# A change to a kernel

A Trainium2 kernel in raw Bass. Each change is traced through the code before it is run; then its result is given, and at the end why.

## The inputs

From the reference program:

~~~python
D_MODEL = 1024
BATCH = 1
SEQ = 256
DEPTH = 2
N_MIXERS = 2
HEAD_DIM = 64
MEM_LEN = 256
MEM_HEADS = 4
MIX_HEADS = D_MODEL // HEAD_DIM - MEM_HEADS
SWA_Q_HEADS = MIX_HEADS
SWA_KV_HEADS = MIX_HEADS // 4
WINDOW = 128
BLOCK = 128
DIFF_HEADS = MIX_HEADS // 2
DIFF_V_DIM = 2 * HEAD_DIM
N_EXPERTS = 64
TOP_K = 8
N_GROUPS = 8
TOPK_GROUPS = 4
EXPERT_HIDDEN = D_MODEL // 4
SHARED_HIDDEN = D_MODEL // 4
ROUTED_SCALE = 2.5
MOE_BLOCK = 256
DN_ALPHA = (2.0 * DEPTH) ** 0.25
DN_BETA = (8.0 * DEPTH) ** -0.25
LN_EPS = 1e-5
NEG = -1e30
kernel_name = 'hybrid_swa_sink_diffattn_memxattn_moe_deepnorm'
_drawn_inputs = setup_inputs
def setup_inputs(seed: int = 0) -> dict:
    key = jax.random.key(seed)
    ks = jax.random.split(key, 24)
    D = D_MODEL
    n_a = (DEPTH + 1) // 2
    n_b = DEPTH // 2
    sd = D ** -0.5
    nrm = lambda k, shape, scale: jax.random.normal(k, shape, jnp.float32) * scale
    qa, kva = SWA_Q_HEADS * HEAD_DIM, SWA_KV_HEADS * HEAD_DIM
    qb, vb = DIFF_HEADS * 2 * HEAD_DIM, DIFF_HEADS * DIFF_V_DIM
    mq = MEM_HEADS * HEAD_DIM
    w_in_a = jnp.concatenate([nrm(ks[0], (n_a, D, qa + kva), sd),
                              nrm(ks[1], (n_a, D, kva), sd * DN_BETA),
                              nrm(ks[2], (n_a, D, mq), sd)], axis=-1)
    w_in_b = jnp.concatenate([nrm(ks[3], (n_b, D, 2 * qb), sd),
                              nrm(ks[4], (n_b, D, vb), sd * DN_BETA),
                              nrm(ks[5], (n_b, D, mq), sd)], axis=-1)
    w_mem_kv = jnp.concatenate([nrm(ks[6], (DEPTH, D, mq), sd),
                                nrm(ks[7], (DEPTH, D, mq), sd * DN_BETA)], axis=-1)
    return {
        'x': nrm(ks[8], (BATCH, SEQ, D), 1.0),
        'mem': nrm(ks[9], (BATCH, MEM_LEN, D), 1.0),
        'w_in_a': w_in_a,
        'sinks': nrm(ks[10], (n_a, SWA_Q_HEADS), 0.5),
        'w_in_b': w_in_b,
        'lambda_qk': nrm(ks[11], (n_b, 4, HEAD_DIM), 0.1),
        'subln_g': 1.0 + nrm(ks[12], (n_b, DIFF_V_DIM), 0.02),
        'w_mem_kv': w_mem_kv,
        'w_out': nrm(ks[13], (DEPTH, D, D), sd * DN_BETA),
        'ln_g': 1.0 + nrm(ks[14], (DEPTH, 2, D), 0.02),
        'ln_b': nrm(ks[15], (DEPTH, 2, D), 0.02),
        'w_router': nrm(ks[16], (DEPTH, D, N_EXPERTS), sd),
        'router_bias': nrm(ks[17], (DEPTH, N_EXPERTS), 0.01),
        'w_gate': nrm(ks[18], (DEPTH, N_EXPERTS, D, EXPERT_HIDDEN), sd),
        'w_up': nrm(ks[19], (DEPTH, N_EXPERTS, D, EXPERT_HIDDEN), sd),
        'w_down': nrm(ks[20], (DEPTH, N_EXPERTS, EXPERT_HIDDEN, D), EXPERT_HIDDEN ** -0.5 * DN_BETA),
        'w_shared_gate': nrm(ks[21], (DEPTH, D, SHARED_HIDDEN), sd),
        'w_shared_up': nrm(ks[22], (DEPTH, D, SHARED_HIDDEN), sd),
        'w_shared_down': nrm(ks[23], (DEPTH, SHARED_HIDDEN, D), SHARED_HIDDEN ** -0.5 * DN_BETA),
    }
def setup_inputs(seed=0):
    import zlib
    import numpy as np
    out = dict(_drawn_inputs(seed))
    spreads = {}
    factors = {'sinks': 2.99, 'subln_g': 3.894}
    for name, (base, spread) in spreads.items():
        noise = np.random.default_rng([zlib.crc32(name.encode()), seed]).standard_normal(out[name].shape)
        drawn = base * np.exp(spread * noise) if base else spread * noise
        out[name] = __import__('jax').numpy.asarray(drawn.astype(out[name].dtype))
    for name, factor in factors.items():
        out[name] = (out[name] * factor).astype(out[name].dtype)
    return out
~~~

## The kernel

This version passes the check below. Parts that the changes do not touch are left out, as marked.

~~~python
import math
from contextlib import ExitStack
import numpy as np
import concourse.bass as bass
from concourse import mybir
F32 = mybir.dt.float32
BF16 = mybir.dt.bfloat16
F32R = mybir.dt.float32r
I32 = mybir.dt.int32
ALU = mybir.AluOpType
ACT = mybir.ActivationFunctionType
AX_X = mybir.AxisListType.X
P = 128
D = 1024
# ... lines 15 to 17 left out
DEPTH = 2
# ... lines 19 to 22 left out
NE = 64
NGROUP = 8
PER_GROUP = NE // NGROUP
TOPK_GROUPS = 4
HID = D // 4
# ... lines 28 to 31 left out
WINDOW = 128
KV_COLS = 2 * KV_HEADS * HD
KT = D // P
TT = SEQ // P
FT = HID // P
SLOTS = 64
TILE_SLOTS = SLOTS // TT
NO_SLOT = 1.0e6
RING = 4
PAIRS = NE // 2
UNROLL = RING // 2
MATRIX = KT * HID
REGION = 6
# ... lines 45 to 50 stand in the diff
RES_OCTET = RES_PAIR // OCT_PAIRS
HEADS_EARLY, HEADS_LATE = slice(0, 10), slice(10, 12)
MASKED = -1.0e32
BIG = 1.0e30
NBUF = 4
BATCH = 4
# ... lines 57 to 66 left out
def build_trunk(nc, x_in, xT_in, memT_in, w_in_a, sinks, w_in_b, lambda_qk, subln_g, w_mem_kv, w_out, ln_g, ln_b,
# ... lines 68 to 111 left out
    with ExitStack() as ctx:
        def sb(name, shape, dt=F32):
            return ctx.enter_context(nc.sbuf_tensor(name, shape, dt))
        named = {}
        def sem(name):
            if name not in named:
                named[name] = ctx.enter_context(nc.semaphore(name))
            return named[name]
# ... lines 120 to 126 left out
        work_at = nc.sbuf_base
# ... lines 128 to 130 left out
        def over(name, shape, at, dt=F32):
            return nc.alloc_sbuf_tensor_at(name, shape, dt, offset=at)
# ... lines 133 to 139 left out
        heads = over("heads", [P, TT, 768], xhalf_at + 8192)
        xg = work[:, 0:4096].rearrange("p (k s) -> p k s", k=KT)
# ... lines 142 to 152 stand in the diff
        scratch = acc[:].rearrange("p t n -> p (t n)")
        score = [scratch[:, i * 257:(i + 1) * 257] for i in range(NBUF)]
        prob = [scratch[:, 1028 + i * 257:1028 + (i + 1) * 257] for i in range(3)] + [work[:, 8192:8449]]
        soft = [over(f"soft{i}", [P, 256], xhalf_at + 1024 * i) for i in range(3)] + [work[:, 8450:8706]]
# ... lines 157 to 161 left out
        ident_bf = sb("ident_bf", [P, P], BF16)
        ones = sb("ones", [P, P], BF16)
# ... lines 164 to 170 stand in the diff
        slots_in_tile = slot_no[:].rearrange("p (t s) -> p t s", s=TILE_SLOTS)
        lower = sb("lower", [P, NGROUP, NGROUP])
        sinkrow = sb("sinkrow", [P, MIX_HEADS])
        biasrow = sb("biasrow", [P, DEPTH, NE])
        lamrow = over("lamrow", [P, 4, HD], xhalf_at + 6144)
        sublnrow = over("sublnrow", [P, 2 * HD], xhalf_at + 7168)
        lamv = sb("lamv", [P, 8])
# ... lines 178 to 189 left out
        hsT = route[:].rearrange("p (f i) t e -> p f (i t e)", f=FT)
        top2 = sb("top2", [P, TT, NGROUP, 8])
        gsc = sb("gsc", [P, TT, NGROUP])
# ... lines 193 to 206 stand in the diff
        cmax = sb("cmax", [P, 1])
# ... lines 208 to 210 left out
        banks = [ctx.enter_context(nc.psum_tensor(f"bank{i}", [P, 512], F32)) for i in range(8)]
        yb = banks[0:2]
        sums = banks[4:8]
        up_bank, gate_bank = banks[2], banks[3]
        gather_bank = (0, 1, 2, 0, 1, 2, 0, 2)
        first_gather_bank = (0, 2, 1, 3, 0, 1, 2, 0)
        yend_bank = (yb[1][:, 0:256], gate_bank[:, 0:256])
# ... lines 218 to 224 left out
        def item_loads(it):
            l, name = it
            at = place_of[it]
# ... lines 228 to 248 left out
        def matrices(first, n=1):
# ... lines 250 to 320 left out
        def by_column(row):
            return row.rearrange("p (m k) -> p k m", k=KT)
        def by_chunk(row):
# ... lines 324 to 330 stand in the diff
        def _(sp):
# ... lines 332 to 335 left out
            def load_part(it, part):
                dst, src = item_loads(it)[part]
                sp.dma_start(dst, src).then_inc(sem(f"landed_{it[1]}_{part}"), 16)
# ... lines 339 to 393 left out
            def last_up(l, units):
                sp.wait_ge(sem(f"hidden_{l}"), units)
                dst = matrices(matrix_at(1, 0, 1), 2).rearrange("p (e k n) -> p e k n", e=2, k=KT)
                src = w_up[l, PAIRS - 1].rearrange("p e (k n) -> p e k n", k=KT)
                for half in range(2):
                    ks = slice(half * KT // 2, (half + 1) * KT // 2)
                    sp.dma_start(dst[:, :, ks, :], src[:, :, ks, :]).then_inc(sem(f"up_landed{UNROLL + half}_{l}"), 16)
# ... lines 401 to 408 stand in the diff
                sp.sem_inc(sem(f"up_landed0_{l}"), 16)
                expert(l, 1, 0, 1)
            def load_up_apart(l):
                sp.dma_start(up_apart, by_k(w_up[l, 0, :, 0, :])).then_inc(sem(f"up_apart_{l}"), 16)
# ... lines 413 to 415 left out
            rows = [[(biasrow[:], router_bias.rearrange("(o a) b -> o a b", o=1).broadcast_to([P, DEPTH, NE])),
# ... lines 417 to 421 left out
            def load_rows(l):
                for dst, src in rows[l]:
                    sp.dma_start(dst, src).then_inc(sem("rows"), 16)
            def load_norm(n, extra):
                sp.wait_ge(sem(f"hidden_{n // 2}"), extra * PAIRS + (RES_PAIR + 1))
# ... lines 427 to 431 left out
            for l in range(DEPTH):
                for it in pre[l]:
                    if it[1] in before_it[l]:
                        used(sp, (l, before_it[l][it[1]]))
                    elif l > 0:
                        of_pair = 0 if place_of[it] >= REGION else 1
                        sp.wait_ge(sem(f"down_done_{l - 1}"), extra * NE + (NE - RING + 2 * of_pair + 2))
# ... lines 439 to 448 left out
                    if it == (0, "out0"):
                        load_rows(0)
                        for i, w in enumerate((ln_g, ln_b)):
                            sp.dma_start(lnrow[:, i, :], w[0, 0:1, :].broadcast_to([P, D])).then_inc(sem("lnrow0"), 16)
                        load_x()
                        pair(0, 0, 0, 2)
                    if it == (1, "in2"):
# ... lines 456 to 462 stand in the diff
                        for e in range(2):
# ... lines 464 to 540 left out
                with sp.If(extra > 0):
                    with sp.Fori(0, extra) as r:
# ... lines 543 to 546 left out
                            sp.sem_inc(sem(f"down_rest{e}_{l}"), 16)
# ... lines 548 to 553 stand in the diff
                            reload_down(l, before + UNROLL * i, i - 1, 1)
# ... lines 555 to 568 left out
            def store(t, cols):
                sp.dma_start(out[0, t * P:(t + 1) * P, cols], x[:, t, cols]).then_inc(sem("out"), 16)
# ... lines 571 to 579 left out
        def _(pool):
            made = sem("const")
            n = 0
            def step(ins):
                nonlocal n
                n += 1
                ins.then_inc(made, 1)
                pool.wait_ge(made, n)
            step(pool.memset(ident[:], 0.0))
            step(pool.affine_select(out=ident[:], in_=ident[:], compare_op=ALU.not_equal, fill=1.0, base=0,
                                    pattern=[[-1, P]], channel_multiplier=1))
            step(pool.tensor_copy(ident_bf[:], ident[:]))
            step(pool.memset(ones[:], 1.0))
            step(pool.affine_select(out=before[:], in_=ones[:], compare_op=ALU.is_gt, fill=0.0, base=0,
                                    pattern=[[1, P]], channel_multiplier=-1))
# ... lines 595 to 598 left out
            step(pool.affine_select(out=negdist[:], in_=negdist[:], compare_op=ALU.is_ge, fill=MASKED, base=P,
                                    pattern=[[-1, 2 * P]], channel_multiplier=1))
            step(pool.affine_select(out=negdist[:], in_=negdist[:], compare_op=ALU.is_ge, fill=MASKED,
                                    base=WINDOW - 1 - P, pattern=[[1, 2 * P]], channel_multiplier=-1))
# ... lines 603 to 612 stand in the diff
            step(pool.memset(eps[:], LN_EPS))
            assert n == CONSTS
            for l in range(DEPTH):
                base = 0 if l == 0 else len(jobs[0])
# ... lines 617 to 659 left out
        def _(pe):
# ... lines 661 to 675 left out
            def product(dst, pairs):
                for n, (a, b) in enumerate(pairs):
                    last = pe.matmul(dst, a, b, start=(n == 0), stop=(n == len(pairs) - 1))
                return last
# ... lines 680 to 683 left out
            for l in range(DEPTH):
# ... lines 685 to 872 left out
                        pe.wait_ge(sem("turned"), pbase + first_product(l, j))
# ... lines 874 to 883 left out
                    pe.wait_ge(sem("turned"), m0 + len(pair))
# ... lines 885 to 979 left out
                pe.wait_ge(sem("rows"), ROWS[l] * 16)
# ... lines 981 to 996 left out
                pe.wait_ge(sem("const"), CONSTS)
# ... lines 998 to 1003 left out
                product(bank[:, TT * NE:2 * TT * NE], [(ones[:], both)]).then_inc(sem("group"), 1)
# ... lines 1005 to 1007 left out
                def s_(name):
                    return sem(f"{name}_{l}")
                def chunk_out(O, c):
                    pe.wait_ge(s_(("xg_act", "xg_dve")[c % 2]), 4 * O + c // 2 + 2)
                def gather(O, backs, bank_of_chunk=gather_bank):
                    pe.wait_ge(s_("hot8_ready"), O + 1)
                    for k in range(KT):
                        earlier = [c for c in range(k) if bank_of_chunk[c] == bank_of_chunk[k]]
                        if earlier:
                            chunk_out(O, earlier[-1])
                        if backs is None and k == 0:
                            pe.wait_ge(sem(f"shared_silu_{l}"), TT)
                        if backs is None and k == 2:
                            pe.wait_ge(sem(f"shared_h_{l}"), TT)
                        if k == 2 and backs is not None:
                            pe.wait_ge(s_("hT_ready"), backs)
                        if k == 1 and backs is not None:
                            pe.wait_ge(s_("back_ready"), backs + 1)
                            pe.wait_ge(s_("gcol_ready"), backs + 1)
                        for t in range(TT):
# ... lines 1028 to 1044 stand in the diff
                    b = j % 2
                    pe.wait_ge(s_(f"gate_landed{2 * b}"), rs * 16 + 16)
# ... lines 1047 to 1061 left out
                def up(U, j, rs, kept, r, place, by_halves=False):
                    b = j % 2
                    pe.wait_ge(s_("hT_ready"), U + 1)
                    pe.wait_ge(s_(f"up_landed{2 * b}"), rs * 16 + 16)
                    if not by_halves:
                        pe.wait_ge(s_(f"up_landed{2 * b + 1}"), rs * 16 + 16)
                    for e in range(2):
                        if kept:
                            pe.wait_ge(s_(f"kept_1{e}"), 16)
                    w = [up_view(b, e) for e in range(2)]
# ... lines 1072 to 1078 stand in the diff
                            pe.wait_ge(s_(f"up_landed{2 * b + 1}"), rs * 16 + 16)
                        for e in range(2):
                            last = pe.matmul(up_bank[slots_of(e), 0:HID], xg[:, k, slots_of(2 * j + e)], w[e][:, k, :],
                                             start=(k == 0), stop=(k == KT - 1))
                    last.then_inc(s_("hidden"), 1)
                def turn_h(U):
                    pe.wait_ge(s_("h_ready"), U + 1)
# ... lines 1086 to 1097 stand in the diff
                            w.append(resident_view(2, e))
                        else:
                            w.append(down_view(b, e))
                    pe.wait_ge(s_("hT_ready"), U + 2)
                    for half in range(2):
                        if half == 0:
                            pe.wait_ge(s_("xg_act"), 4 * gathers + 1)
                        else:
                            pe.wait_ge(s_("xg_dve"), 4 * gathers + 1)
                            pe.wait_ge(s_("back_ready"), turned + 1)
                            pe.wait_ge(s_("gcol_ready"), turned + 1)
# ... lines 1109 to 1126 stand in the diff
                    for e in range(2):
                        pe.wait_ge(s_(f"down_landed{2 * b + e}"), r * (STEPS * 16) + STEPS * 16)
                        w.append(down_view(b, e))
                    pe.wait_ge(s_("hT_ready"), U + 2)
                    for part, (dst, cols) in enumerate([(yb[0][:], slice(0, 512)), (yend_bank[0], slice(512, 768)),
# ... lines 1132 to 1134 left out
                                pe.wait_ge(s_(f"down_rest{e}"), r * 16 + 16)
# ... lines 1136 to 1171 stand in the diff
                    for q in ((), (0,), (1, 2), (3,))[shared or 0]:
# ... lines 1173 to 1189 stand in the diff
                    for j in range(OCT_PAIRS):
                        unit(r, RES_OCTET, j, shared=j, kept=(j == 0), kept_before=(j == 1))
                    with pe.Fori(RES_OCTET + 1, OCTETS - 1) as o:
                        for j in range(OCT_PAIRS):
                            unit(r, o, j)
# ... lines 1195 to 1201 stand in the diff
                    scatter_end(1).then_inc(s_("rounded"), 1)
                for n in (2, 0, 3, 1):
# ... lines 1204 to 1209 stand in the diff
            src = bank_at(G[0, f"k{n}"])
# ... lines 1211 to 1218 left out
        def _(act):
# ... lines 1220 to 1223 left out
            def copy(dst, src):
                return act.activation(dst, src, ACT.Copy)
            def scaled(dst, src):
                return act.activation(dst, src, ACT.Copy, scale=SCALE)
            for it, part in (((0, "in1"), 0), ((0, "in1"), 1), ((0, "in0"), 0), ((0, "in0"), 1)):
                dst, src = item_loads(it)[part]
# ... lines 1230 to 1233 left out
            for l in range(DEPTH):
# ... lines 1235 to 1290 left out
                        .then_inc(sem("turned"), 1)
# ... lines 1292 to 1342 left out
                act.activation(rsc[:], bank_of(g, TT, NE), ACT.Exp, scale=-1.0).then_inc(read, 1)
# ... lines 1344 to 1346 left out
                def shared_out(t, r):
                    act.wait_ge(sem(f"shared_turned_{l}"), r * TT + (t + 1))
                    copy(hsT[:, :, t * P:(t + 1) * P], shared_hT.rearrange("p (f s) -> p f s", f=FT)).then_inc(sem(f"shared_hT_{l}"), 1)
                def s_(name):
                    return sem(f"{name}_{l}")
                def silu(U):
                    act.wait_ge(s_("gated"), U + 1)
                    act.activation(sg, gate_bank[:, 0:HID], ACT.Silu).then_inc(s_("silu"), 1)
# ... lines 1355 to 1396 stand in the diff
                act.sem_inc(s_("shared_hT"), 1)
                act.wait_ge(s_("routed"), 1)
# ... lines 1399 to 1407 stand in the diff
                    for j in range(OCT_PAIRS):
                        unit(r, RES_OCTET, j, shared=j)
# ... lines 1410 to 1416 left out
                act.activation(passed, x[:, 1, :], ACT.Copy, scale=-1.0 / D, accum_out=mv[:, 1, 0:1]).then_inc(sem("mean_less"), 1)
                norm_std(2 * l + 1, 0)
                act.wait_ge(sem("mean_less"), l + 1)
                act.activation(passed, x[:, 1, :], ACT.Square, bias=mv[:, 1, 0:1], accum_out=mv[:, 1, 1:2]).then_inc(sem("stats"), 1)
                act.wait_ge(sem("stats"), TT * (2 * l + 1) + 2)
                act.activation(std[:, 1, :], mv[:, 1, 1:2], ACT.Sqrt, scale=1.0 / D, bias=eps[:]).then_inc(sem("std"), 1)
        @block.vector
        def _(dve):
# ... lines 1425 to 1431 left out
            def copy(dst, src):
                return dve.tensor_copy(dst, src)
# ... lines 1434 to 1455 left out
            for l in range(DEPTH):
# ... lines 1457 to 1492 left out
                    dve.wait_ge(sem("rows"), ROWS[1] * 16)
# ... lines 1494 to 1591 left out
                dve.wait_ge(sem("rows"), ROWS[l] * 16)
# ... lines 1593 to 1628 left out
                def s_(name):
                    return sem(f"{name}_{l}")
                def equal(dst, slots, e, n, r):
                    dve.wait_ge(s_("slots_set"), r + 1)
                    shape = [P, TT, n, slots.shape[-1]]
# ... lines 1634 to 1642 stand in the diff
                dve.wait_ge(sem("chosen"), l + 1)
                shared_hidden(0)
                g = G[l, "rank"]
# ... lines 1646 to 1668 left out
                dve.tensor_tensor(gp[2], gate[:], gp[1], ALU.subtract).then_inc(s_("gates_set"), 1)
                one_hot(0, 0, 0, 0)
                def gathered(O, bank_of_chunk=gather_bank):
# ... lines 1672 to 1730 stand in the diff
                    last_octet = True
                    for j in range(OCT_PAIRS):
                        unit(r, OCTETS - 1, j, last=(j == OCT_PAIRS - 1))
# ... lines 1734 to 1777 left out
~~~

## The check

Each version is built for the chip and then run in the instruction-level simulator with its race detector on. The run must end, and the outputs must be finite and agree with the reference within bounds. A version can fail by a data race, a semaphore race, a deadlock, NaN or inf, wrong values, a read of memory that it has not written, or a refusal by the build. The simulator fills memory that was never written with NaN and refuses most reads of bytes that still belong to an earlier tile. The race detector takes semaphore waits and drains, with what follows from them, as order. Queue order serves between TensorE's matmuls and transposes, except in the row-tile case below; on another engine it does not order a compute instruction's write after an earlier compute instruction's read, whatever the distance. It also counts as data races, when nothing orders them, two engines on one PSUM bank and 32-partition quadrant, reads included; two matmuls from different row tiles of one tiling mode into one bank and quadrant; and two Pool instructions in which different Q7 cores both read or both write the same 16 partitions, the cores being counted from each operand's start partition. A wait on an engine's compute instruction covers its earlier compute instructions. Most reads of SBUF or PSUM bytes last written under another tensor's name are refused, padding included.

## Change 1, to the kernel above

~~~diff
--- before.py
+++ after.py
@@ -45,6 +45,8 @@
 STEPS = PAIRS // UNROLL
 OCTET = 8
 OCT_PAIRS = OCTET // 2
+QUAD = 4
+QUADS = NE // QUAD
 OCTETS = NE // OCTET
 RES_PAIR = 16
 RES_STEP = RES_PAIR // UNROLL
@@ -142,11 +144,10 @@
         hidrow = work[:, 4096:4352]
         hT = [work[:, c:c + 256].rearrange("p (f s) -> p f s", f=FT) for c in (4352, 4864)]
         sg = work[:, 4608:4864]
-        yhalf = over("yhalf", [P, 2, D], work_at + 4 * 5120, F32R)
         yend = [work[:, 5120 + c:5120 + c + 256] for c in (512, 768)]
         hot8 = over("hot8", [P, TT, OCTET * TILE_SLOTS], work_at + 4 * 7168, F32R)
-        back = [over(f"back{i}", [P, P], work_at + 4 * (8192 + P * i), F32R) for i in range(OCT_PAIRS)]
-        hot_tile = [over(f"hot_tile{i}", [P, TT, 2 * TILE_SLOTS], work_at + 4 * (8704 + 64 * i), BF16) for i in range(2)]
+        back = [over(f"back{i}", [P, TT, P], work_at + 4 * (8192 + TT * P * i), F32R) for i in range(OCT_PAIRS // 2)]
+        hot_tile = [over(f"hot_tile{i}", [P, TT, QUAD * TILE_SLOTS], work_at + 4 * (8704 + P * i), BF16) for i in range(2)]
         sgs = work[:, 3584:4096].rearrange("p (t n) -> p t n", t=TT)
         hsrow = work[:, 7680:8192].rearrange("p (t n) -> p t n", t=TT)
         shared_wd = acc[:]
@@ -164,7 +165,9 @@
         zeros = sb("zeros", [P, 512], BF16)
         before = sb("before", [P, P], BF16)
         negdist = over("negdist", [P, 2 * P], xhalf_at + 3072)
+        apart_at = nc.sbuf_base
         apart = sb("apart", [P, FT, D])
+        yhalf = [over(f"yhalf{t}", [P, 2, D], at, F32R) for t, at in enumerate((work_at + 4 * 5120, apart_at))]
         up_apart = work[:, 5120:7168].rearrange("p (k n) -> p k n", k=KT)
         iota0 = sb("iota0", [P, TT * TILE_SLOTS])
         slot_no = sb("slot_no", [P, TT * TILE_SLOTS])
@@ -193,14 +196,15 @@
         cmp1 = sb("cmp1", [P, TT, NGROUP, NGROUP])
         cmp2 = sb("cmp2", [P, TT, NGROUP, NGROUP])
         grank = sb("grank", [P, TT, NGROUP])
-        gmask = sb("gmask", [P, TT, NGROUP])
+        gmask = gsc
         goff = sb("goff", [P, TT, NGROUP])
         top8 = sb("top8", [P, TT, 8])
         chosen = sb("chosen", [P, TT, NE], BF16)
         gparts = sb("gparts", [P, TT, NE, 3], BF16)
         gcol = sb("gcol", [P, OCT_PAIRS])
-        own_block = sb("own_block", [P, 2 * TT, 3])
-        slot_parts = sb("slot_parts", [P, 2 * TT, 3])
+        own_block = sb("own_block", [P, TT, QUAD, 3])
+        slot_parts = cmp1[:].rearrange("p t g h -> p t (g h)")[:, :, 0:QUAD * 3]
+        gend = lamv[:, 5:6]
         gsum = sb("gsum", [P, TT])
         grec = sb("grec", [P, TT])
         rank = sb("rank", [P, TT, NE])
@@ -324,7 +328,7 @@
             return row.rearrange("p (k m) -> p k m", k=KT)
         block = ctx.enter_context(nc.Block())
         IDENT = 2
-        CONSTS = 15
+        CONSTS = 19
         ROWS = (2, 5)
         WARM = 9
         @block.sync
@@ -401,8 +405,9 @@
             def reload(l, units, i, b, kept=False):
                 reload_gate(l, units, i, b, kept)
                 reload_up(l, units, i, b, kept)
-            def next_down(l):
-                sp.dma_start(apart[:], w_down[l, 1, :, 1, :].rearrange("p (f n) -> p f n", f=FT)).then_inc(sem("down_apart"), 16)
+            def load_down_apart(l):
+                sp.dma_start(apart[:], w_down[l, 1, :, 1, :].rearrange("p (f n) -> p f n", f=FT)).then_inc(sem(f"up_apart_{l}"), 16)
+            def next_down_rest(l):
                 sp.sem_inc(sem(f"down_landed{RING - 1}_{l}"), 16)
                 expert(l, 1, RING - 1, 2)
             def next_up(l):
@@ -456,7 +461,8 @@
                         used(sp, (1, "in3"))
                         next_up(1)
                     if it == (l, ("shared", "out1")[l]):
-                        next_down(l)
+                        load_down_apart(l)
+                        next_down_rest(l)
                     if it == (l, ("out1", "shared")[l]):
                         expert(l, 0, 2, 1)
                     if it[1] == ("out0", "in2")[l]:
@@ -548,6 +554,7 @@
                         reload(l, before + 2, 0, 1)
                         reload_down(l, before + 1, 0, 0)
                         sp.wait_ge(sem(f"rounded_{l}"), r + 1)
+                        load_down_apart(l)
                         load_up_apart(l)
                         with sp.Fori(1, RES_STEP) as i:
                             reload(l, before + UNROLL * i + 1, i, 0)
@@ -603,10 +610,13 @@
             step(pool.iota(iota0[:], pattern=[[0, TT], [1, TILE_SLOTS]], base=1,
                            channel_multiplier=0, allow_small_or_imprecise_dtypes=True))
             step(pool.memset(own_block[:], 1.0))
-            step(pool.affine_select(out=own_block[:], in_=own_block[:], compare_op=ALU.is_ge, fill=0.0, base=0,
-                                    pattern=[[-TILE_SLOTS, 2 * TT], [0, 3]], channel_multiplier=1))
-            step(pool.affine_select(out=own_block[:], in_=own_block[:], compare_op=ALU.is_ge, fill=0.0, base=TILE_SLOTS - 1,
-                                    pattern=[[TILE_SLOTS, 2 * TT], [0, 3]], channel_multiplier=-1))
+            for first, block in ((0, own_block[:, 0]), (QUAD // 2, own_block[:, 1, 0:2]), (0, own_block[:, 1, 2:4])):
+                wide = block.shape[1]
+                row = first * TILE_SLOTS
+                step(pool.affine_select(out=block, in_=block, compare_op=ALU.is_ge, fill=0.0, base=-row,
+                                        pattern=[[-TILE_SLOTS, wide], [0, 3]], channel_multiplier=1))
+                step(pool.affine_select(out=block, in_=block, compare_op=ALU.is_ge, fill=0.0, base=row + TILE_SLOTS - 1,
+                                        pattern=[[TILE_SLOTS, wide], [0, 3]], channel_multiplier=-1))
             step(pool.memset(lower[:], 1.0))
             step(pool.affine_select(out=lower[:], in_=lower[:], compare_op=ALU.is_gt, fill=0.0, base=0,
                                     pattern=[[1, NGROUP], [-1, NGROUP]], channel_multiplier=0))
@@ -1028,17 +1038,21 @@
                             last = product(banks[bank_of_chunk[k]][:, t * 256:(t + 1) * 256],
                                            [(xhalf[:, part, t, k * P:(k + 1) * P], hot8[:, t, :]) for part in range(2)])
                         last.then_inc(s_("gathered"), 1)
-                def turn_back(U, e, b):
-                    pe.wait_ge(s_("hot_ready"), U + 1)
-                    pe.wait_ge(s_("back_ready"), U + 1)
-                    pe.wait_ge(s_("gcol_ready"), U + 1)
-                    hots = hot_tile[b][:].rearrange("p t s -> p (t s)")
-                    product(banks[1][:, 128:140], [(hots, gparts[:, :, bass.ds(e, 2), :].rearrange("p t e i -> p t (e i)"))])
-                    pe.transpose(banks[1][:, 0:64].bitcast(BF16), hots, ident_bf[:]).then_inc(s_("hot_used"), 1)
+                def turn_back(Q, e, q):
+                    pe.wait_ge(s_("hot_ready"), Q + 1)
+                    pe.wait_ge(s_("back_ready"), Q + 1)
+                    pe.wait_ge(s_("gcol_ready"), Q + 1)
+                    for t in range(TT):
+                        hots = hot_tile[q][:, t, :]
+                        product(banks[1][:, P + 12 * t:P + 12 * t + 12],
+                                [(hots, gparts[:, t, bass.ds(e, QUAD), :].rearrange("p e i -> p (e i)"))])
+                        last = pe.transpose(banks[1][:, 64 * t:64 * t + 64].bitcast(BF16), hots, ident_bf[:])
+                    last.then_inc(s_("hot_used"), 1)
                 def slots_of(e, t=None):
                     first, n = (e * SLOTS, SLOTS) if t is None else (e * SLOTS + t * TILE_SLOTS, TILE_SLOTS)
                     return slice(first, first + n)
-                def rows_of(t, e=None):
+                def rows_of(odd, t, e=None):
+                    t = t ^ odd
                     first, n = (t * 2 * TILE_SLOTS, 2 * TILE_SLOTS) if e is None else ((2 * t + e) * TILE_SLOTS, TILE_SLOTS)
                     return slice(first, first + n)
                 def gate(U, O, j, rs, kept, first):
@@ -1072,7 +1086,7 @@
                     if kept:
                         w = [resident_view(1, e) for e in range(2)]
                     if place == 0:
-                        pe.wait_ge(s_("up_apart"), r * 16 + 16)
+                        pe.wait_ge(s_("up_apart"), r * 32 + 32)
                         w[0] = up_apart
                     for k in range(KT):
                         if by_halves and k == KT // 2:
@@ -1086,12 +1100,12 @@
                     for f in range(FT):
                         last = pe.transpose(hT_bank[:, f * P:(f + 1) * P], hidrow[:, f:HID:FT], ident[:])
                     last.then_inc(s_("h_turned"), 1)
-                def down(U, b, rs, gathers, turned, kept, is_apart):
+                def down(U, b, rs, gathers, turned, kept, is_apart, r):
                     w = []
                     for e in range(2):
                         pe.wait_ge(s_(f"down_landed{2 * b + e}"), rs * 16 + 16)
                         if is_apart and e == 1:
-                            pe.wait_ge(sem("down_apart"), (l + 1) * 16)
+                            pe.wait_ge(s_("up_apart"), r * 32 + 32)
                             w.append(apart)
                         elif kept and kept_down(l, e):
                             pe.wait_ge(s_(f"kept_2{e}"), 16)
@@ -1109,18 +1123,20 @@
                         for f in range(FT):
                             for t in range(TT):
                                 for e in range(2):
-                                    last = pe.matmul(yb[half][rows_of(t, e), :], hT[b][:, f, slots_of(e, t)],
+                                    last = pe.matmul(yb[half][rows_of(b, t, e), :], hT[b][:, f, slots_of(e, t)],
                                                      w[e][:, f, half * 512:half * 512 + 512], start=(f == 0), stop=(f == FT - 1))
                         last.then_inc(s_("down_done"), 1)
-                def scatter_half(half, b):
+                def scatter_half(half, q, odd, place_of_tile):
                     for n in range(2):
                         for t in range(TT):
-                            pe.matmul(sums[2 * t + half][:], back[b][rows_of(t), :],
-                                      yhalf[rows_of(t), n, half * 512:half * 512 + 512], start=False, stop=False)
+                            rows = rows_of(odd, t)
+                            pe.matmul(sums[2 * t + half][:], back[q][rows, t, :],
+                                      yhalf[place_of_tile[t]][rows, n, half * 512:half * 512 + 512], start=False, stop=False)
                 def scatter_end(i):
                     for t in range(TT):
-                        last = pe.matmul(sums[2 * t + 1][:, i * 256:(i + 1) * 256], back[OCT_PAIRS - 1][rows_of(t), :].bitcast(F32),
-                                         yend[i][rows_of(t), :], start=False, stop=False)
+                        rows = rows_of(1, t)
+                        last = pe.matmul(sums[2 * t + 1][:, i * 256:(i + 1) * 256], back[1][rows, t, :].bitcast(F32),
+                                         yend[i][rows, :], start=False, stop=False)
                     return last
                 def down_last(r, U, b):
                     w = []
@@ -1136,36 +1152,47 @@
                         for f in range(FT):
                             for t in range(TT):
                                 for e in range(2):
-                                    last = pe.matmul(dst[rows_of(t, e), :], hT[b][:, f, slots_of(e, t)], w[e][:, f, cols],
+                                    last = pe.matmul(dst[rows_of(b, t, e), :], hT[b][:, f, slots_of(e, t)], w[e][:, f, cols],
                                                      start=(f == 0), stop=(f == FT - 1))
                         if part == 1:
                             last.then_inc(s_("end_ready"), 1)
                         else:
                             last.then_inc(s_("down_done"), 1)
-                def scatter(U, b):
+                def scatter(U, q, odd, place_of_tile):
                     pe.wait_ge(s_("y_parted"), 2 * U + 2)
                     for half in range(2):
-                        scatter_half(half, b)
-                def unit(r, o, j, place=3, last=False, kept=False, kept_before=False, shared=None):
+                        scatter_half(half, q, odd, place_of_tile)
+                def scatter_quad(U, q):
+                    pe.wait_ge(s_("y_parted"), 2 * U + 2)
+                    for half in range(2):
+                        for t in range(TT):
+                            for n in range(2):
+                                pe.matmul(sums[2 * t + half][:], back[q][:, t, :], yhalf[t][:, n, half * 512:half * 512 + 512],
+                                          start=False, stop=False)
+                def unit(r, o, j, place=3, last=False, kept=False, kept_before=False, shared=None, early=False):
                     O = r * OCTETS + o
                     U = O * OCT_PAIRS + j
                     b = j % 2
                     rs = 2 * O + j // 2
+                    turned = 2 * O + (1, 2, 2, 3)[j]
                     if shared in (1, 2):
                         pe.wait_ge(sem(f"shared_hT_{l}"), r * TT + (shared + 1))
                     gate(U, O, j, rs, kept, place == 0)
                     if last:
-                        scatter(U - 2, j - 2)
-                        down(U - 1, 1 - b, 2 * O + (j - 1) // 2, O + 1, U + 1, False, False)
+                        scatter_quad(U - 2, 0)
+                        down(U - 1, 1 - b, 2 * O + (j - 1) // 2, O + 1, 2 * O + 2, False, False, r)
                         up(U, j, rs, kept, r, place, by_halves=True)
-                        scatter(U - 1, j - 1)
+                        scatter(U - 1, 1, 0, (0, 1))
                         turn_h(U)
                         down_last(r, U, b)
                         return
                     up(U, j, rs, kept, r, place)
-                    if place > 1:
-                        scatter(U - 2, (j - 2) % OCT_PAIRS)
-                    turn_back(U + 1, OCTET * o + 2 * j + 2, 1 - b)
+                    if place in (2, 3) and early:
+                        scatter(U - 2, 0, b, (0, 0))
+                    elif b == 1 and not early:
+                        scatter_quad(U - 2, 1 - j // 2)
+                    if b == 1:
+                        turn_back(2 * O + j // 2 + 1, OCTET * o + 2 * j + 2, 1 - j // 2)
                     turn_h(U)
                     if shared in (0, 1):
                         shared_turn(shared, r)
@@ -1173,17 +1200,17 @@
                         shared_down(q, r)
                     ahead = j == OCT_PAIRS - 1
                     if ahead:
-                        gather(O + 1, U + 2)
+                        gather(O + 1, turned)
                     if place > 0:
-                        down(U - 1, 1 - b, 2 * O + (j - 1) // 2, O + 1 + ahead, U + 2, kept_before, place == 2)
+                        down(U - 1, 1 - b, 2 * O + (j - 1) // 2, O + 1 + ahead, turned, kept_before, place == 2, r)
                 pe.wait_ge(sem("xlo"), TT * (l + 1))
                 with pe.Fori(0, rounds) as r:
                     gather(r * OCTETS, None, first_gather_bank)
                     chunk_out(r * OCTETS, 5)
                     pe.wait_ge(s_("gates_set"), 1)
-                    turn_back(r * PAIRS, 0, 0)
+                    turn_back(r * QUADS, 0, 0)
                     for j in range(OCT_PAIRS):
-                        unit(r, 0, j, place=j)
+                        unit(r, 0, j, place=j, early=True)
                     with pe.Fori(1, RES_OCTET) as o:
                         for j in range(OCT_PAIRS):
                             unit(r, o, j)
@@ -1195,7 +1222,7 @@
                     for j in range(OCT_PAIRS):
                         unit(r, OCTETS - 1, j, last=(j == OCT_PAIRS - 1))
                     pe.wait_ge(s_("y_parted"), r * (2 * PAIRS) + (2 * PAIRS - 1))
-                    scatter_half(0, OCT_PAIRS - 1)
+                    scatter_half(0, 1, 1, (0, 0))
                     pe.wait_ge(s_("y_first"), r * (2 * PAIRS) + 2 * PAIRS)
                     scatter_end(0)
                     pe.wait_ge(s_("y_parted"), r * (2 * PAIRS) + 2 * PAIRS)
@@ -1204,6 +1231,9 @@
                     pe.matmul(sums[n][:, 0:2], zeros[:, 0:P], zeros[:, 0:2], start=False, stop=True).then_inc(s_("summed"), 1)
         def by_expert(row):
             return row.rearrange("p (e t s) -> p t e s", t=TT, s=TILE_SLOTS)
+        def tile_rows(j):
+            half = P // TT
+            return [(slice(h * half, (h + 1) * half), h ^ j % 2, 2 * (j // 2) + (h ^ j % 2)) for h in range(2)]
         def by_tile(bank):
             return bank[:].rearrange("p (t e s) -> p t e s", t=TT, s=TILE_SLOTS)
         def kv_heads(eng, copy, n):
@@ -1355,42 +1385,48 @@
                 def hT_out(U, b):
                     act.wait_ge(s_("h_turned"), U + 1)
                     copy(hT[b], hT_bank.rearrange("p (f s) -> p f s", f=FT)).then_inc(s_("hT_ready"), 1)
-                def y_out(U, j):
-                    act.wait_ge(s_("gcol_ready"), U + 2)
+                def y_out(O, j, early):
+                    U = O * OCT_PAIRS + j
+                    act.wait_ge(s_("gcol_ready"), 2 * O + j // 2 + 2)
                     for half in range(2):
+                        part = slice(half * 512, half * 512 + 512)
                         act.wait_ge(s_("down_done"), 2 * U + half + 1)
-                        act.activation(yhalf[:, 0, half * 512:half * 512 + 512], yb[half][:], ACT.Copy, scale=gcol[:, j:j + 1])\
-                           .then_inc(s_("y_first"), 1)
+                        for rows, t, g in tile_rows(j):
+                            last = act.activation(yhalf[0 if early else t][rows, 0, part], yb[half][rows, :], ACT.Copy,
+                                                  scale=gcol[rows, g:g + 1])
+                        last.then_inc(s_("y_first"), 1)
                 def y_end(r, U):
-                    act.wait_ge(s_("gcol_ready"), U + 2)
                     act.wait_ge(s_("down_done"), 2 * U + 1)
-                    act.activation(yhalf[:, 0, 0:512], yb[0][:], ACT.Copy, scale=gcol[:, OCT_PAIRS - 1:OCT_PAIRS]).then_inc(s_("y_first"), 1)
+                    act.activation(yhalf[0][:, 0, 0:512], yb[0][:], ACT.Copy, scale=gend).then_inc(s_("y_first"), 1)
                     act.wait_ge(s_("end_ready"), r + 1)
-                    act.activation(yend[0], yend_bank[0], ACT.Copy, scale=gcol[:, OCT_PAIRS - 1:OCT_PAIRS]).then_inc(s_("y_first"), 1)
+                    act.activation(yend[0], yend_bank[0], ACT.Copy, scale=gend).then_inc(s_("y_first"), 1)
                 def gathered(O, bank_of_chunk=gather_bank):
                     for k in range(0, KT, 2):
                         act.wait_ge(s_("gathered"), KT * O + k + 2)
                         copy(by_expert(xg[:, k, :]), by_tile(banks[bank_of_chunk[k]])).then_inc(s_("xg_act"), 1)
-                def back_out(U, b):
-                    act.wait_ge(s_("hot_used"), U + 3)
-                    copy(back[b][:], banks[1][:, 0:64].bitcast(BF16)).then_inc(s_("back_ready"), 1)
-                def unit(r, o, j, first=False, last=False, shared=None):
+                def back_out(Q, q):
+                    act.wait_ge(s_("hot_used"), Q + 3)
+                    copy(back[q][:].rearrange("p t n -> p (t n)"), banks[1][:, 0:P].bitcast(BF16)).then_inc(s_("back_ready"), 1)
+                def unit(r, o, j, early=False, last=False, shared=None):
                     O = r * OCTETS + o
                     U = O * OCT_PAIRS + j
                     silu(U)
                     if last:
-                        y_out(U - 1, (j - 1) % OCT_PAIRS)
+                        y_out(O, j - 1, False)
                         hT_out(U, j % 2)
                         y_end(r, U)
                         return
-                    back_out(U + 1, (j + 1) % OCT_PAIRS)
+                    if j % 2 == 1:
+                        back_out(2 * O + j // 2 + 1, 1 - j // 2)
                     hT_out(U, j % 2)
                     if shared in (0, 1):
                         shared_out(shared, r)
                     if j == OCT_PAIRS - 1:
                         gathered(O + 1)
-                    if not first:
-                        y_out(U - 1, (j - 1) % OCT_PAIRS)
+                    if j > 0:
+                        y_out(O, j - 1, early and j < 3)
+                    elif not early:
+                        y_out(O - 1, OCT_PAIRS - 1, False)
                 act.sem_inc(s_("xg_act"), 1)
                 act.sem_inc(s_("back_ready"), 1)
                 act.sem_inc(s_("hT_ready"), 1)
@@ -1399,9 +1435,9 @@
                 rounds = act.value_load(nround_i[0:1, l:l + 1], min_val=0, max_val=3) + 1
                 with act.Fori(0, rounds) as r:
                     gathered(r * OCTETS, first_gather_bank)
-                    back_out(r * PAIRS, 0)
+                    back_out(r * QUADS, 0)
                     for j in range(OCT_PAIRS):
-                        unit(r, 0, j, first=(j == 0))
+                        unit(r, 0, j, early=True)
                     with act.Fori(1, RES_OCTET) as o:
                         for j in range(OCT_PAIRS):
                             unit(r, o, j)
@@ -1634,9 +1670,16 @@
                     slots = slots.rearrange("p t (u s) -> p t u s", u=1).broadcast_to(shape)
                     ranks = rank[:, :, bass.ds(e, n)].rearrange("p t (e o) -> p t e o", o=1).broadcast_to(shape)
                     return dve.tensor_tensor(dst.rearrange("p t (e s) -> p t e s", e=n), slots, ranks, ALU.is_equal)
-                def one_hot(U, e, b, r):
-                    dve.wait_ge(s_("hot_used"), U + 1)
-                    equal(hot_tile[b][:], slots_in_tile, e, 2, r).then_inc(s_("hot_ready"), 1)
+                def one_hot(Q, e, q, r):
+                    dve.wait_ge(s_("hot_used"), Q + 1)
+                    dve.wait_ge(s_("slots_set"), r + 1)
+                    for t, place, first, n in ((0, 0, 0, QUAD), (1, 0, 2, 2), (1, 2, 0, 2)):
+                        shape = [P, n, TILE_SLOTS]
+                        slots = slots_in_tile[:, t, :].rearrange("p (u s) -> p u s", u=1).broadcast_to(shape)
+                        ranks = rank[:, t, bass.ds(e + first, n)].rearrange("p (e o) -> p e o", o=1).broadcast_to(shape)
+                        dst = hot_tile[q][:, t, place * TILE_SLOTS:(place + n) * TILE_SLOTS]
+                        last = dve.tensor_tensor(dst.rearrange("p (e s) -> p e s", e=n), slots, ranks, ALU.is_equal)
+                    last.then_inc(s_("hot_ready"), 1)
                 def one_hot8(O, e, r):
                     dve.wait_ge(s_("gathered"), KT * O + 1)
                     equal(hot8[:], slots_in_tile, e, OCTET, r).then_inc(s_("hot8_ready"), 1)
@@ -1672,59 +1715,68 @@
                     for k in range(1, KT, 2):
                         dve.wait_ge(s_("gathered"), KT * O + k + 2)
                         copy(by_expert(xg[:, k, :]), by_tile(banks[bank_of_chunk[k]])).then_inc(s_("xg_dve"), 1)
-                def slot_gates(U, j):
-                    dve.wait_ge(s_("back_ready"), U + 2)
-                    dve.scalar_tensor_tensor(out=slot_parts[:].rearrange("p b i -> p (b i)"), in0=banks[1][:, 128:140], scalar=1.0,
-                                             in1=own_block[:].rearrange("p b i -> p (b i)"), op0=ALU.mult, op1=ALU.mult,
-                                             accum_out=gcol[:, j:j + 1]).then_inc(s_("gcol_ready"), 1)
+                def slot_gates(Q, q):
+                    dve.wait_ge(s_("back_ready"), Q + 2)
+                    for t in range(TT):
+                        last = dve.scalar_tensor_tensor(out=slot_parts[:, t, :], in0=banks[1][:, P + 12 * t:P + 12 * t + 12], scalar=1.0,
+                                                        in1=own_block[:, t].rearrange("p e i -> p (e i)"), op0=ALU.mult, op1=ALU.mult,
+                                                        accum_out=gcol[:, 2 * q + t:2 * q + t + 1])
+                    last.then_inc(s_("gcol_ready"), 1)
                 def hidden(U):
                     dve.wait_ge(s_("silu"), U + 1)
                     dve.wait_ge(s_("hidden"), U + 1)
                     dve.tensor_tensor(hidrow, sg, up_bank[:, 0:HID], ALU.mult).then_inc(s_("h_ready"), 1)
-                def y_out(U, j):
-                    dve.wait_ge(s_("gcol_ready"), U + 2)
+                def y_out(O, j, early):
+                    U = O * OCT_PAIRS + j
+                    dve.wait_ge(s_("gcol_ready"), 2 * O + j // 2 + 2)
                     for half in range(2):
                         part = slice(half * 512, half * 512 + 512)
                         dve.wait_ge(s_("y_first"), 2 * U + half + 1)
-                        dve.scalar_tensor_tensor(out=yhalf[:, 1, part], in0=yb[half][:], scalar=gcol[:, j:j + 1],
-                                                 in1=yhalf[:, 0, part].bitcast(F32), op0=ALU.mult, op1=ALU.subtract)\
-                           .then_inc(s_("y_parted"), 1)
+                        for rows, t, g in tile_rows(j):
+                            y = yhalf[0 if early else t]
+                            last = dve.scalar_tensor_tensor(out=y[rows, 1, part], in0=yb[half][rows, :], scalar=gcol[rows, g:g + 1],
+                                                            in1=y[rows, 0, part].bitcast(F32), op0=ALU.mult, op1=ALU.subtract)
+                        last.then_inc(s_("y_parted"), 1)
                 def y_end(U):
-                    dve.wait_ge(s_("gcol_ready"), U + 2)
                     dve.wait_ge(s_("y_first"), 2 * U + 1)
-                    dve.scalar_tensor_tensor(out=yhalf[:, 1, 0:512], in0=yb[0][:], scalar=gcol[:, OCT_PAIRS - 1:OCT_PAIRS],
-                                             in1=yhalf[:, 0, 0:512].bitcast(F32), op0=ALU.mult, op1=ALU.subtract)\
+                    dve.scalar_tensor_tensor(out=yhalf[0][:, 1, 0:512], in0=yb[0][:], scalar=gend,
+                                             in1=yhalf[0][:, 0, 0:512].bitcast(F32), op0=ALU.mult, op1=ALU.subtract)\
                        .then_inc(s_("y_parted"), 1)
                     dve.wait_ge(s_("down_done"), 2 * U + 2)
-                    dve.tensor_scalar(yend[1], yend_bank[1], gcol[:, OCT_PAIRS - 1:OCT_PAIRS], None, ALU.mult).then_inc(s_("y_parted"), 1)
-                def unit(r, o, j, first=False, last=False):
+                    dve.tensor_scalar(yend[1], yend_bank[1], gend, None, ALU.mult).then_inc(s_("y_parted"), 1)
+                def unit(r, o, j, early=False, last=False):
                     O = r * OCTETS + o
                     U = O * OCT_PAIRS + j
-                    b = j % 2
                     if last:
-                        y_out(U - 1, (j - 1) % OCT_PAIRS)
+                        y_out(O, j - 1, False)
+                        for rows, t, g in tile_rows(j):
+                            dve.tensor_copy(gend[rows], gcol[rows, g:g + 1])
                         hidden(U)
                         dve.memset(hsrow, 0.0).then_inc(s_("shared_rest"), 1)
                         dve.tensor_scalar(slot_no[:], slot_no[:], float(TILE_SLOTS), None, ALU.add).then_inc(s_("slots_set"), 1)
                         one_hot8(O + 1, 0, r + 1)
-                        one_hot(U + 1, 0, 0, r + 1)
+                        one_hot(2 * O + 2, 0, 0, r + 1)
                         y_end(U)
                         return
-                    one_hot(U + 1, OCTET * o + 2 * j + 2, 1 - b, r)
+                    if j % 2 == 1:
+                        one_hot(2 * O + j // 2 + 1, OCTET * o + 2 * j + 2, 1 - j // 2, r)
                     hidden(U)
-                    slot_gates(U + 1, (j + 1) % OCT_PAIRS)
+                    if j % 2 == 1:
+                        slot_gates(2 * O + j // 2 + 1, 1 - j // 2)
                     if j == 0 and not last_octet:
                         one_hot8(O + 1, OCTET * o + OCTET, r)
                     if j == OCT_PAIRS - 1:
                         gathered(O + 1)
-                    if not first:
-                        y_out(U - 1, (j - 1) % OCT_PAIRS)
+                    if j > 0:
+                        y_out(O, j - 1, early and j < 3)
+                    elif not early:
+                        y_out(O - 1, OCT_PAIRS - 1, False)
                 with dve.Fori(0, rounds) as r:
                     last_octet = False
                     gathered(r * OCTETS, first_gather_bank)
-                    slot_gates(r * PAIRS, 0)
+                    slot_gates(r * QUADS, 0)
                     for j in range(OCT_PAIRS):
-                        unit(r, 0, j, first=(j == 0))
+                        unit(r, 0, j, early=True)
                     with dve.Fori(1, OCTETS - 1) as o:
                         for j in range(OCT_PAIRS):
                             unit(r, o, j)
~~~

### Trace

1. The diff, in order.
- Constants: `QUAD = 4`, `QUADS = 16`.
- `back` becomes two `[P, TT, P]` tensors at work columns 8192 to 8704. `hot_tile` becomes `[P, TT, 128]` BF16 at 8704 to 8960.
- `yhalf` becomes two tensors, the second over `apart`.
- `gmask` becomes `gsc`, `slot_parts` a view of `cmp1`, `gend` column 5 of `lamv`. `own_block` is reshaped and `CONSTS` goes to 19.
- SP: `load_down_apart` runs once per round and shares `up_apart_{l}`.
- PE: `turn_back` per quad (bank 1, columns 0 to 152), `rows_of` with parity, `scatter_quad`, `turned` in place of `U + 2`.
- ACT and DVE: `tile_rows`, `back_out`, `one_hot` and `slot_gates` per quad, `y_out` by row halves, `gend` in the last unit.

2. Constants. The old `own_block` took one memset and two selects. The new one takes one memset and six selects, four more steps, so 15 becomes 19. Tile 0 gets expert e on rows 32e. Tile 1 gets experts 0,1 on rows 64 and up, and experts 2,3 on rows 0 to 63. Closed.

3. Do rows and gates match? `one_hot` puts tile 1's experts 2,3 at place 0 and experts 0,1 at place 2. `rows_of(b, t, e)` for an odd unit puts t=0 on rows 64:128 and t=1 on rows 0:64. `tile_rows(1)` gives (0:64, t=1, g=1) and (64:128, t=0, g=0), and `tile_rows(3)` gives g=3 and g=2. `slot_gates` writes column `2 * q + t`. All agree, and output partitions start at 0, 32, 64 or 96.

4. Quad counts. The passing use of `back_ready` implies that after quad Q its value is Q+2 (`act.sem_inc(s_("back_ready"), 1)`), and `gcol_ready` follows the same pattern. In octet O, units j=0..3 have the latest turned quad 2O, 2O+1, 2O+1, 2O+2. `turned` is 2O+1, 2O+2, 2O+2, 2O+3, and `down` waits for `turned + 1` on `back_ready` and `gcol_ready`: 2O+2, 2O+3, 2O+3, 2O+4. These match exactly.

5. Even units after the first octet no longer scatter, so the `y_parted` wait is gone there. Is `yb` rewritten before `y_out(U-2)` has read it? In PE unit U, `turn_h(U)` waits for `h_ready` U+1. DVE `hidden(U)` follows DVE's own `y_out` of U-2 and waits for `silu(U)`, which follows ACT's. `down(U-1)` comes after `turn_h(U)`. Closed through `pe.wait_ge(s_("h_ready"), U + 1)`.

6. `yhalf[1]` over `apart`. In octet 0, units 0 and 1 use `yhalf[0]` only. Unit 1's `down` reads `apart`, and unit 2's `y_out` is the first writer of `yhalf[1]`, after its own `down_done`. The next round reloads after `rounded_{l}`, which follows all scatters. `up_apart` at r*32+32 needs both full DMA counts, so a partial landing cannot satisfy it. The position of layer 1's first load relative to layer 0's last scatter depends on lines left out.

7. Row tiles in `sums`. Unit 0's scatter writes bank 4 from rows 0:64, unit 1's from rows 64:128. The second waits for `y_parted` of unit 1, which rests on `down_done` of `down(1)`, issued after the first scatter. The final `scatter_half(0, 1, 1, (0, 0))` is separated from `scatter(U - 1, 1, 0, (0, 1))` by `down_last` in the same way. Closed.

8. `gend` is written by DVE before `hidden(U)`. ACT reads it after `down_done` 2U+1, reached through `h_ready`, `h_turned` and `hT_ready`. DVE's own read follows `y_first`, at the end of that chain. `back[q]` and `gcol` are rewritten only after the quad's scatter, since `turn_back` follows it on PE and `back_out` waits for `hot_used`. Closed.

9. The other user of the changed argument is `gather(O + 1, turned)`, formerly `gather(O + 1, U + 2)`. Inside it `backs` serves three waits. For k=1 they are `back_ready` and `gcol_ready` at `backs + 1`, now 2O+4, correct. For k=2 it is the unchanged line `pe.wait_ge(s_("hT_ready"), backs)`. Does that semaphore also count quads? It does not: `hT_out(U, b)` increments it once per unit. With the initial `act.sem_inc(s_("hT_ready"), 1)`, `hT_out(U)` brings it to U+2.

10. Numbers at j=3. O=0: U=3, formerly a wait for 5, meaning `hT_out(3)` done. Now `backs` = 3, met by `hT_out(1)`. O=3: U=15, formerly 17, now 9. O=6: U=27, formerly 29, now 15. The wait no longer covers the transposed hidden block of the current unit.

11. What did it protect? `gather_bank[2]` is 2, which is `up_bank`. The definition of `hT_bank` is left out. Printed waits place it: `up(U, ...)` waits for `hT_ready` U+1, that is `hT_out(U-1)`, before writing `up_bank`, and the k=2 wait guards the gather's first write of bank 2. In both places ACT's copy out of `hT_bank` is awaited just before bank 2 is written, so `hT_bank` is most plausibly the unused half of bank 2.

12. Does another wait cover it? PE unit 3 issues `turn_h(U)` and then the gather. The k=1 `back_ready` comes from `back_out`, which ACT runs before `hT_out(U, j % 2)`. `gcol_ready` comes from DVE after `hidden` and `back_ready`, neither of which follows `hT_out`. `hot8_ready` is older. For k=2 `earlier` is empty, so no `chunk_out` applies. `down`'s wait, which for U-1 is itself one unit short of `hT_out(U)`, comes after the gather. Nothing orders ACT's read of `hT_bank` against the k=2 matmuls.

13. PE would write bank 2, columns 0 to 511 on all quadrants, while ACT may be reading the transposed block there. The Trainium skill's PSUM page says two engines on one bank and quadrant at once collide, and that guarding must be by bank and quadrant. The overwritten columns could also corrupt hT.

14. Remaining places. `hot_tile` reaches work column 8960, and the size of `work` is left out. `gmask = gsc` and column 5 of `lamv` depend on lines left out. No cycle appears: `one_hot` at j=1 and j=3 precedes `hidden`, and PE needs it only before `turn_h`.

15. Ranking: the weakened `hT_ready` wait in `gather` is met at unit 3 of the first octet on every schedule. The overlay questions are only possible. The forecast is a data race on PSUM bank 2 between TensorE's gather and ScalarE's `hT_out`, with the placement of `hT_bank` as the one inferred link.

Verdict before the run: it fails with a data race (chance of passing: 8 in 100).

### Result

The version failed with a data race.

~~~text
PsumBankConflict: PSUM bank conflict (core 0): PE WRITE(bank2) and the earlier Activation READ(bank2) both use PSUM bank 2, partitions 0-31, and nothing orders them: the earlier instruction is Activation instruction #142 and engine PE is only synchronized with Activation instructions through #141.
Prior Instruction I-7091 : ACT Activation wait:S[h_turned_0]>=R[Activation_tmp_7082] out=[dt.float32@work_set+4864:[[8960, 128], [1, 256]]] in=[dt.float32@bank2_set+256:[[512, 128], [1, 256]], 0, 1, 0] func=ActivationFunctionType.Copy  update:S[hT_ready_0]++1
Current Instruction I-2188 :  PE Matmult wait:S[hT_ready_0]>=R[PE_tmp_2019] out=[dt.float32@bank2_set:[[512, 128], [1, 256]]] in=[dt.float32r@hot8_50_set:[[512, 128], [1, 256]], dt.float32r@xhalf_set+256:[[4096, 128], [1, 128]]] start_tensor_calc=True stop_tensor_calc=False tile_size=(128, 128) tile_position=(0, 0) 
~~~

## Trying a fix

Steps 9 to 13 found it: the PE write of bank2 from `hot8` is `gather`'s k=2 matmul. Its `hT_ready_0` wait now counts quads. The Activation read at `bank2_set+256`, instruction #142 updating `hT_ready_0`, is `hT_out`; PE had synchronized only through #141.

~~~diff
--- before.py
+++ after.py
@@ -1031,5 +1031,5 @@
                             pe.wait_ge(sem(f"shared_h_{l}"), TT)
                         if k == 2 and backs is not None:
-                            pe.wait_ge(s_("hT_ready"), backs)
+                            pe.wait_ge(s_("hT_ready"), OCT_PAIRS * O + 1)
                         if k == 1 and backs is not None:
                             pe.wait_ge(s_("back_ready"), backs + 1)
~~~

For the gathered octet O, the preceding unit is 4O-1, so its `hT_out` brings `hT_ready` to 4O+1, exactly the restored count. `turn_h` precedes the gather, so no cycle appears. The quad waits for `back_ready` and `gcol_ready` stay. Remaining risk lies in what the early stop hid: `apart` reloads across layers, the reuse of `gsc`, `cmp1` and `lamv`, and row tiles in `sums`; the printed orders favour a pass. Chance of passing: 75 in 100.

The patched version passed the check.

The run confirms the repair under the simulator's check; the version was not run on a chip. It cures the fault: `OCT_PAIRS * O + 1` in the gathered octet equals the former `U + 2`, so only the needed order returns. It gives up only the overlap that raced and keeps the quad waits and every other part of the change. No other printed wait shows the same slip.

## Why change 1 failed

The rule is the check's and that of the Trainium skill's PSUM page: two engines on one bank and quadrant need order, even at disjoint columns. Before the change, `gather(O + 1, U + 2)` gave the `hT_ready` wait a count of units, which covered ACT's latest copy. By the same page, an overlap on a chip raises `PSUM_COLLISION` and can return wrong data; the `t` = 1 matmul would also overwrite the columns being read.

The trace in hindsight. The forecast before the first run was right. Steps 9 to 12 decided it: `backs` changed unit while `hT_ready` did not, and no other wait covered ACT's copy. The counts in step 10 hold when recounted.

Step 11 inferred the place of `hT_bank`, whose definition is left out. The message bears the inference out.

Steps 6 and 14 left doubts that rest on omitted lines: layer 1's first load into `apart`, the size of `work`, `gmask = gsc` and column 5 of `lamv`. The message shows rows of 8960 elements in `work`, which `hot_tile` just fills. The patched version keeps all four and passes the simulator's check, so none of them fails there.

To carry over. When a counter's unit changes, here from pairs to quads, list every wait inside the callee that uses the passed argument and recount each against what increments that semaphore, especially one that guards a PSUM bank shared with another engine.
